# A change to a kernel

A Trainium2 kernel in raw Bass for eight cores. Each change is traced through the code before it is run; then its result is given, and at the end why.

## The inputs

From the reference program:

~~~python
D_MODEL = 2048
BATCH = 4
SEQ = 2048
DEPTH = 2
DEC_BATCH = 32
DEC_SEQ = 1
PAST_LEN = 16384
MIX_WIDTH = D_MODEL
ATTN_WIDTH = MIX_WIDTH // 2
GM_WIDTH = MIX_WIDTH - ATTN_WIDTH
HEAD_DIM = 64
N_HEADS = ATTN_WIDTH // HEAD_DIM
N_KV_HEADS = N_HEADS // 4
GQA_GROUP = N_HEADS // N_KV_HEADS
WINDOW = 128
ROPE_THETA = 10000.0
CHUNK = 128
GM_HEADS = 8
GM_HD = GM_WIDTH // GM_HEADS
D_FF = 11 * D_MODEL // 4
CONV_W = 3
KV_WIDTH = N_KV_HEADS * HEAD_DIM
IN_COLS = ATTN_WIDTH + 2 * KV_WIDTH + 2 * GM_WIDTH
EPS = 1e-6
NEG = -1e30
def setup_inputs(seed: int = 0) -> dict:
    key = jax.random.key(seed)
    ks = jax.random.split(key, 24)
    nrm = lambda k, shape, s: jax.random.normal(k, shape, dtype=jnp.float32) * s
    D = D_MODEL
    return {
        "x_prompt": nrm(ks[0], (BATCH, SEQ, D), 1.0),
        "x_sample": nrm(ks[1], (DEC_BATCH, DEC_SEQ, D), 1.0),
        "cache_k": nrm(ks[2], (DEPTH, DEC_BATCH, WINDOW, N_KV_HEADS, HEAD_DIM), 1.0),
        "cache_v": nrm(ks[3], (DEPTH, DEC_BATCH, WINDOW, N_KV_HEADS, HEAD_DIM), 1.0),
        "state_conv": nrm(ks[4], (DEPTH, DEC_BATCH, CONV_W - 1, D_FF), 1.0),
        "c_prompt": nrm(ks[5], (BATCH, D), 1.0),
        "c_sample": nrm(ks[6], (DEC_BATCH, D), 1.0),
        "w_ada": nrm(ks[7], (DEPTH, D, 6 * D), 0.3 * D ** -0.5),
        "b_ada": nrm(ks[8], (DEPTH, 6 * D), 0.02),
        "g_norm1": 1.0 + nrm(ks[9], (DEPTH, D), 0.02),
        "g_norm2": 1.0 + nrm(ks[10], (DEPTH, D), 0.02),
        "w_in": nrm(ks[11], (DEPTH, D, IN_COLS), D ** -0.5),
        "gm_gain": 1.0 + nrm(ks[12], (DEPTH, GM_WIDTH), 0.02),
        "gm_ws": nrm(ks[13], (DEPTH, GM_HEADS, CHUNK, CHUNK), CHUNK ** -0.5),
        "gm_bs": 1.0 + nrm(ks[14], (DEPTH, GM_HEADS, CHUNK), 0.02),
        "sinks": nrm(ks[15], (DEPTH, N_HEADS), 1.0),
        "w_out": nrm(ks[16], (DEPTH, MIX_WIDTH, D), MIX_WIDTH ** -0.5),
        "w_gate": nrm(ks[17], (DEPTH, D, D_FF), D ** -0.5),
        "w_up": nrm(ks[18], (DEPTH, D, D_FF), D ** -0.5),
        "conv_w": nrm(ks[19], (DEPTH, CONV_W, D_FF), CONV_W ** -0.5),
        "conv_b": nrm(ks[20], (DEPTH, D_FF), 0.02),
        "w_down": nrm(ks[21], (DEPTH, D_FF, D), D_FF ** -0.5),
        "g_final": 1.0 + nrm(ks[22], (D,), 0.02),
    }
~~~

## The kernel

This version passes the check below. Parts that the changes do not touch are left out, as marked.

~~~python
import contextlib
import numpy as np
import concourse.bass as bass
import concourse.mybir as mybir
from concourse.bass_utils import run_bass_kernel_spmd
F32 = mybir.dt.float32
BF16 = mybir.dt.bfloat16
AF = mybir.ActivationFunctionType
ALU = mybir.AluOpType
AX = mybir.AxisListType
D = 2048
NCH = 16
DFF = 5632
NFF = 44
SG = 4
C0 = 124
X0 = 252
PC = 1408
HW = PC - C0 + SG
XW = PC - X0 + SG
PAST = 16384
# ... lines 22 to 28 stand in the diff
    return list(zip(cut[:-1], cut[1:]))
TABLE = [("cT", 80), ("b", 192), ("g", 80), ("cw", 264), ("cb", 88), ("sk", 32), ("skr", 4), ("w00", 16), ("flag", 1),
# ... lines 31 to 45 left out
def slab_list():
    out = [("ada", 0, j) for j in FIRST]
# ... lines 48 to 61 stand in the diff
            if fc >= 4 and fc % 2 == 0:
                out += [("dn", l, fc // 4 - 1, (fc % 4) // 2)]
# ... lines 64 to 69 left out
SLABS = slab_list()
SLAB = {k: s for s, k in enumerate(SLABS)}
class Counts:
    def __init__(self, nc, es, noted):
        self.nc, self.es, self.noted = nc, es, noted
# ... lines 75 to 80 left out
    def up(self, name, key=None, by=1):
        sem = self.sem(name)
        self.n[name] += by
        self.now[name, key] = self.n[name]
        return sem, by
    def at(self, name, key=None):
        sem = self.sem(name)
# ... lines 88 to 99 stand in the diff
    return home, before
def emit(nc, es, noted):
    def din(name, shape):
        return nc.dram_tensor(name, list(shape), F32, kind="ExternalInput").ap()
    def dout(name, shape):
        return nc.dram_tensor(name, list(shape), F32, kind="ExternalOutput").ap()
    w_all = din("w_all", [len(SLABS), 128, 4096])
    x0_d = din("x0", [128, NCH, X0 - C0])
    x_d = din("x", [128, NCH, XW])
# ... lines 109 to 114 left out
    wsT_d = din("wsT", [2, 128, 8 * 128])
    gain_d = din("gain", [2, 1024])
# ... lines 117 to 121 left out
    gmvs_o = dout("gmvs", [2, SG, 1024])
    akeep_o = dout("akeep", [2, 128, NFF * 6])
# ... lines 124 to 135 stand in the diff
    tableb = sb("tableb_s", [128, TABBW], BF16)
    scT = sb("scT", [128, NCH, 5], BF16)
# ... lines 138 to 141 left out
    eps = sb("eps", [128, 1])
    sacc = sb("sacc", [128, NCH, SG])
# ... lines 144 to 149 stand in the diff
    def tabb(name, a=0, b=None):
        o, w = TABB[name]
        return tableb[:, o + a:o + (w if b is None else b)]
    ident, ones, mean = tabb("ident"), tabb("ones"), tabb("mean")
    bank = [es.enter_context(nc.psum_tensor("P%d" % i, [128, 512], F32)) for i in range(8)]
# ... lines 155 to 157 left out
    busy = [("banks", None)] * 8
    at_bank = {}
    def nxt():
        b = turn[0]
        turn[0] = (b + 1) % around[0]
        return b
    home, before = slab_homes(noted)
    nth = [1 + home[:s].count(home[s]) for s in range(len(SLABS))]
    finished = [0]
    def done(s, name, key):
        T.now["order", s] = finished[0]
        T.now["done", s] = (name, key)
        finished[0] += 1
# ... lines 171 to 176 stand in the diff
    def slab(s, k):
        return ring[home[s]][:, :].rearrange("p (k n) -> p k n", k=k)
    hc = lambda g: g - C0
    xc = lambda g: g - X0
    def pe_ada(l, j):
        s = SLAB["ada", l, j]
        b = nxt()
        at_bank["ada", l, j] = b
        pe_slab(s)
        pe.wait_ge(*at(*busy[b]))
        v = slab(s, 16)
        for q in range(2):
            for c in range(NCH):
                ins = pe.matmul(bank[b][:, q * 8:q * 8 + 5], v[:, c, q * 128:(q + 1) * 128], scT[:, c, :], start=(c == 0),
                                stop=(c == NCH - 1))
        ins.then_inc(*up("ada_mm", (l, j)))
        done(s, "ada_mm", (l, j))
        busy[b] = ("ada_add", (l, j))
    def dve_ada(l, j):
        b = at_bank["ada", l, j]
        dve.wait_ge(*at("ada_mm", (l, j)))
        dve.tensor_tensor(out=modT[:, l, 2 * j:2 * j + 2, :],
                          in0=bank[b][:, 0:16].rearrange("p (q n) -> p q n", q=2)[:, :, 0:5],
                          in1=tab("b", l * 96 + 2 * j, l * 96 + 2 * j + 2).unsqueeze(2).to_broadcast([128, 2, 5]),
                          op=ALU.add).then_inc(*up("ada_add", (l, j)))
    def dve_gain(l, pi):
        off = 16 if pi == 0 else 64
# ... lines 204 to 229 left out
        for name, key in ready:
# ... lines 231 to 248 left out
        busy[q] = ("nrm_sqrt", (nm, n))
# ... lines 250 to 265 left out
        for name, key in h_free:
# ... lines 267 to 302 left out
        for name, key in h_free:
# ... lines 304 to 318 left out
    def prologue():
# ... lines 320 to 349 left out
        def dve_pair(k):
# ... lines 351 to 355 left out
            for n in range(nt):
# ... lines 357 to 364 left out
                src = x0[:, ch:ch + 2, :] if a < X0 else xT[:, ch:ch + 2, xc(a):xc(b)]
# ... lines 366 to 394 left out
        def pe_side():
            pe.wait_ge(*at("scT"))
            pe.wait_ge(*at("tableb_in"))
            around[0] = 4
            for k, j in enumerate(FIRST):
                pe_ada(0, j)
                if k < 4:
                    for n in range(nt):
                        pe_mean(nt * k + n)
            around[0] = 8
# ... lines 405 to 415 left out
        def dve_side():
            dve.memset(sacc[:, :, :], 0.0).then_inc(*up("banks"))
            dve.memset(eps[:, :], EPS).then_inc(*up("eps"))
            dve.wait_ge(*at("table_in"))
            dve.tensor_scalar(out=nsk[:, :], in0=tab("sk"), scalar1=-1.0, scalar2=None, op0=ALU.mult).then_inc(*up("nsk", 0))
            dve.tensor_scalar(out=nskr[:, :], in0=tab("skr"), scalar1=-1.0, scalar2=None, op0=ALU.mult).then_inc(
                *up("nsk", 1))
            for j in FIRST[:FREE]:
                dve_ada(0, j)
            for n in range(nt):
                norm_dve_root(nm, n)
            for k in range(8):
                for j in FIRST[max(2 * k, FREE):2 * k + 2]:
                    dve_ada(0, j)
                dve_pair(k)
        def pool_side():
            pool.dma_start(out=tableb[:, :], in_=tableb_d).then_inc(*up("tableb_in", None, 16))
# ... lines 433 to 438 stand in the diff
        kb0, qb0, o0 = L["kb"], L["qb"], L["o0"]
        qh = 128 * qb0 - 4
        NK = 11 - kb0
        kvs = list(range(kb0, 11)) + ["small"]
        qs = list(range(qb0, 11)) + ["small"]
        nq = len(qs)
        WX = PC + SG - o0
        offs = [0]
        def mem(name, shape, dt=F32):
            size = int(np.prod(shape[1:])) * (4 if dt == F32 else 2)
            t = place("%s_%d" % (name, l), offs[0], shape, dt)
            offs[0] += -(-size // 32) * 32
            return t
# ... lines 452 to 455 left out
        kb = [mem("kb%d" % i, [128, 128], BF16) for i in range(2)]
# ... lines 457 to 471 left out
        o_out = offs[0]
        PT = [mem("PT%d" % i, [128, 8, 128], BF16) for i in range(2)]
# ... lines 474 to 481 stand in the diff
            if b != "small":
                return b - 1
            return 10 + l + (1 if kind == "q" else 0)
        def rows(b):
            return 8 if b == "small" else 128
        def pe_kv(p, n):
# ... lines 488 to 494 left out
            pe.wait_ge(*at(*busy[q]))
            v = slab(s, 16)
            if p == 0 and b == "small":
                pe.wait_ge(*at("h_small", l))
# ... lines 499 to 536 left out
        def pe_qtr(p, n):
# ... lines 538 to 541 left out
            src = qb[n % 2]
# ... lines 543 to 612 left out
        def pe_values(p, n):
# ... lines 614 to 630 left out
            else:
                pe.wait_ge(*at("p_T", (l, p, n, 0)))
                pe.wait_ge(*at("p_Td", (l, p, n, 1)))
                for i in range(2):
                    for par in range(2):
                        for kc in range(2):
                            ins = pe.matmul(bank[q][64 * par:64 * par + 64, i * 256:(i + 1) * 256],
                                            V[:, qs[n] - 1 - kb0 + kc, i * 64:(i + 1) * 64],
                                            PT[i][:, par * 4 + kc * 2:par * 4 + kc * 2 + 2, :], start=(kc == 0),
# ... lines 640 to 645 stand in the diff
                pe_slab(SLAB["kv", l, p])
                for t in range(len(kvs) + 1):
# ... lines 648 to 653 left out
                for t in range(nq + 4):
                    if t < nq:
                        pe_q(p, t)
                    if 0 <= t - 2 < nq:
# ... lines 658 to 663 stand in the diff
                        pe_ada(0, ada[8 * p + t - 1][2])
                    if 0 <= t - 2 < nq:
                        pe_scores(p, t - 2)
            around[0] = 8
        def act_exp(p, n):
            if qs[n] == "small":
# ... lines 670 to 672 left out
                act.activation(out=Ps[:, :], in_=bank[q][0:64, 0:136], func=AF.Exp, bias=s[0:64, 1, 0:1], scale=0.125,
                               accum_out=s[0:64, 3, 0:1]).then_inc(*up("exp", (l, p, n, 1)))
# ... lines 675 to 715 left out
        def act_o(p, n):
# ... lines 717 to 719 left out
            src = bank[q][:, 0:512].rearrange("p (c n) -> p c n", c=4)
            if b == "small":
                src = bank[q][:, 0:32].rearrange("p (c n) -> p c n", c=4)
# ... lines 723 to 726 left out
            else:
                act.activation(out=actA[:, 4 * p:4 * p + 4, ac(128 * b):ac(128 * b) + 128], in_=src,
                               func=AF.Copy).then_inc(*up("o_T", (l, p, n)))
        def act_kv(p, n):
# ... lines 731 to 735 left out
            if b in (10, "small"):
                f = vf if b == 10 else vs_
                act.activation(out=f[0:R, :], in_=bank[q][0:R, 128:256], func=AF.Copy).then_inc(*up("v_f32", (l, p, n)))
            act.activation(out=dst, in_=bank[q][0:R, 128:256], func=AF.Copy).then_inc(*up("v_copy", (l, p, n)))
        def act_kT(p, n):
# ... lines 741 to 743 left out
            act.wait_ge(*at("k_tr", (l, p, n)))
# ... lines 745 to 750 stand in the diff
            for p in range(2):
                if p:
                    act.wait_ge(*at("pv_mm", (l, p - 1, nq - 1)))
# ... lines 754 to 759 left out
                for t in range(nq + 4):
                    if 0 <= t - 3 < nq:
                        act_exp(p, t - 3)
                    if 0 <= t - 2 < nq:
# ... lines 764 to 769 stand in the diff
            x = src.rearrange("p (h a f) -> p h a f", h=nh, a=2)
            cb = tab("cos", ri * 32, ri * 32 + 32)[0:R, :].unsqueeze(1).to_broadcast([R, 2 * nh, 32])
# ... lines 772 to 778 left out
            dve.tensor_tensor(out=b[:, :, 1, :], in0=x[:, :, 0, :], in1=sn, op=ALU.mult).then_inc(*up("rope_t", key))
            dve.wait_ge(*at("rope_t", key))
            return dve.tensor_tensor(out=dst, in0=a, in1=tb[0:R, 0:64 * nh], op=ALU.add)
        def dve_small_h():
            dve.wait_ge(*at("h_act", (nm, len(TILES[nm]) - 1, 3)))
# ... lines 784 to 829 left out
        def dve_small_q(p):
            n = nq - 1
            q = at_bank["qtr", p, n]
            src = bankb[q][0:64, 0:64].rearrange("p (i r) -> p i r", i=2)
# ... lines 834 to 880 left out
        def dve_pnorm(p, n):
            for i in (1,) if qs[n] == "small" else range(2):
# ... lines 883 to 888 left out
                dve.tensor_tensor(out=s[0:R, 5, 0:w], in0=s[0:R, 3, 0:w], in1=s[0:R, 4, 0:w], op=ALU.add).then_inc(
# ... lines 890 to 897 left out
        def dve_pT(p, n):
# ... lines 899 to 902 left out
            if n:
                dve.wait_ge(*at("pv_mm", (l, p, n - 1)))
            else:
# ... lines 906 to 911 stand in the diff
            dve.memset(Qz[:, :, :], 0.0).then_inc(*up("Qz_zero", l))
            for p in range(2):
# ... lines 914 to 917 left out
                for t in range(nq + 4):
# ... lines 919 to 926 left out
                    if 0 <= t - 3 < nq:
# ... lines 928 to 936 stand in the diff
                elif l:
                    pool.wait_ge(*at("down_mm", (0, 10, 15, 2)))
                    pool.wait_ge(*at("keep_out", 0))
                pool.dma_start(out=cK[:, :, :].rearrange("p k n -> p (k n)"), in_=ckT_d[l, p]).then_inc(
                    *up("cache_in", (l, p, 0), 16))
                pool.dma_start(out=cV[:, :, :].rearrange("p k n -> p (k n)"), in_=cv_d[l, p]).then_inc(
                    *up("cache_in", (l, p), 16))
# ... lines 944 to 949 stand in the diff
                sp.wait_ge(*at("k_f32", (l, p, n10)))
                sp.dma_start(out=kwin_o[l, :, cols], in_=kf[:, :]).then_inc(*up("kv_out", (l, p, 0), 16))
                sp.wait_ge(*at("v_f32", (l, p, n10)))
                sp.dma_start(out=vwin_o[l, :, cols], in_=vf[:, :]).then_inc(*up("kv_out", (l, p, 1), 16))
                sp.wait_ge(*at("k_f32", (l, p, nsm)))
                sp.dma_start(out=kws_o[l, :, 127, cols], in_=ks_[4:8, :]).then_inc(*up("kv_out", (l, p, 2), 16))
# ... lines 956 to 962 stand in the diff
        dve.wait_ge(*at(*wait))
        ins = dve.scalar_tensor_tensor(out=xT[:, m, xc(a):xc(a) + p], in0=bank[b][:, 0:p],
                                       scalar=modT[:, l, gate + m, 0:1], in1=xT[:, m, xc(a):xc(a) + p], op0=ALU.mult,
                                       op1=ALU.add)
        if z == PC + SG:
            ins = dve.tensor_copy(out=sacc[:, m, :], in_=bank[b][:, p:w])
        ins.then_inc(*up(*mark))
    def dve_samples(l, gate, wait, key):
        dve.wait_ge(*at(*wait))
        dve.tensor_tensor(out=sacc[:, :, :], in0=sacc[:, :, :], in1=modT[:, l, gate:gate + 16, 1:5], op=ALU.mult).then_inc(
            *up("x_s1", key))
        dve.wait_ge(*at("x_s1", key))
        dve.tensor_tensor(out=xT[:, :, xc(PC):xc(PC) + SG], in0=xT[:, :, xc(PC):xc(PC) + SG], in1=sacc[:, :, :],
                          op=ALU.add).then_inc(*up("x_s2", key))
    def pe_out(l, kind, act_of, order, tiles, extra):
        seen = []
        o0 = LAYER[l]["o0"]
        for n, (j, ti) in enumerate(order):
# ... lines 981 to 986 left out
            for mi in range(4):
# ... lines 988 to 990 left out
                pe.wait_ge(*at(*busy[b]))
# ... lines 992 to 994 left out
                ins.then_inc(*up("out_mm", (l, kind, m, ti)))
# ... lines 996 to 1064 stand in the diff
                pe_slab(s)
            v = slab(s, 16)
            for ti, (a, z) in enumerate(tiles):
                q = nxt()
                at_bank["u", h, ti] = q
                pe.wait_ge(*at(*busy[q]))
                for c in range(NCH):
                    ins = pe.matmul(bank[q][:, 0:z - a], v[:, c, (h % 2) * 128:(h % 2) * 128 + 128], hT[:, c, hc(a):hc(z)],
                                    start=(c == 0), stop=(c == NCH - 1))
# ... lines 1074 to 1081 stand in the diff
                at_bank["sg", h, x] = q
                pe.wait_ge(*at(*busy[q]))
# ... lines 1084 to 1180 stand in the diff
            for h in range(8):
# ... lines 1182 to 1204 stand in the diff
            for n in [NG - 1, NG - 2] + list(range(NG - 2)):
                b = groups[n]
# ... lines 1207 to 1211 left out
                else:
                    ins = dve.scalar_tensor_tensor(out=Gall[:, :, n, :], in0=Gall[:, :, n, :], scalar=rstd[:, n, 1:2],
                                                   in1=gain[:, :].rearrange("p (h c) -> p h c", h=8), op0=ALU.mult,
# ... lines 1215 to 1237 stand in the diff
                for m in range(16):
                    dve_into_x(l, 32, m, at_bank["og", m, ti], *tiles[ti], ("out_mm", (l, "og", m, ti)),
# ... lines 1240 to 1242 left out
                if ti:
                    norm_dve_root(nm2, ti - 1)
                    norm_dve_apply(nm2, ti - 1, [("u_mm", (l, 7, 2))])
# ... lines 1246 to 1269 stand in the diff
        f0 = L["f0"]
        fw = lambda g: g - f0
        tiles = pairs(L["fcut"])
# ... lines 1273 to 1306 left out
        def pe_side():
            for fc in range(NFF):
# ... lines 1309 to 1311 left out
                dn = downs(fc)
# ... lines 1313 to 1385 left out
            dve_into_x(l, 80, m, at_bank["dn", g, m, ti], *tiles[ti], ("down_mm", (l, g, m, ti)),
                       ("down_add", (l, g, m, ti)))
# ... lines 1388 to 1410 left out
        def dve_side():
# ... lines 1412 to 1423 left out
            for fc in range(NFF):
                dn = downs(fc)
# ... lines 1426 to 1474 left out
        def pool_side():
            for key in SLABS[SLAB["gu", l, 0]:SLAB["dn", l, 10, 1] + 1]:
                pool_slab(SLAB[key])
        def sp_side():
# ... lines 1479 to 1481 left out
            sp.wait_ge(*at("state_in", l))
            sp.dma_start(out=skeep_o[l], in_=st[:, 1, :, :].rearrange("p f s -> p (f s)")).then_inc(
                *up("keep_out", (l, 0), 16))
            for k in range(4):
                sp.dma_start(out=kws_o[l, k, 0:127, :], in_=cache_k[l, k, 1:128, :]).then_inc(*up("keep_out", (l, 1, k), 16))
                sp.dma_start(out=vws_o[l, k, 0:127, :], in_=cache_v[l, k, 1:128, :]).then_inc(*up("keep_out", (l, 2, k), 16))
            sp.wait_ge(*at("akeep", (l, NFF - 1)))
            sp.dma_start(out=akeep_o[l], in_=akeep[:, :, :].rearrange("p f s -> p (f s)")).then_inc(*up("keep_out", l, 16))
            if l == 1:
                for n, (a, z) in enumerate(tiles):
                    for c4 in range(4):
                        sp.wait_ge(*at("fin_y", (n, c4)))
                        sp.dma_start(out=y_o[:, 4 * c4:4 * c4 + 4, a - f0:z - f0],
                                     in_=xT[:, 4 * c4:4 * c4 + 4, xc(a):xc(z)]).then_inc(*up("y_out", (n, c4), 16))
                sp.wait_ge(*at("y_out", (2, 3)))
                sp.wait_ge(*at("keep_out", 1))
# ... lines 1498 to 1510 stand in the diff
    first = bass.Bass("TRN2", target_bir_lowering=False)
    with contextlib.ExitStack() as es:
        noted = emit(first, es, None)
# ... lines 1514 to 1524 left out
def _slab(key, w):
    kind, l = key[0], key[1]
# ... lines 1527 to 1558 left out
    for s, key in enumerate(SLABS):
# ... lines 1560 to 1580 left out
    def putb(name, a, rows=128):
# ... lines 1582 to 1601 left out
        bi, half = ci // 2, ci % 2
# ... lines 1603 to 1643 left out
    R = res.results
# ... lines 1645 to 1653 left out
        bi, half = ci // 2, ci % 2
# ... lines 1655 to 1671 left out
~~~

## The check

Each version is built for the chip and then run in the instruction-level simulator with its race detector on. The run must end, and the outputs must be finite and agree with the reference within bounds. A version can fail by a data race, a semaphore race, a deadlock, NaN or inf, wrong values, a read of memory that it has not written, or a refusal by the build. The simulator fills memory that was never written with NaN and refuses most reads of bytes that still belong to an earlier tile.

## Change 1, to the kernel above

~~~diff
--- before.py
+++ after.py
@@ -22,7 +22,9 @@
 EPS = 1e-6
 NEG = -1e30
 NS = 4
+FAR = 2
 REGION = 48000
+AWAY = 3
 LAYER = [dict(kb=1, qb=2, o0=252, n0=252, f0=254, cut=[252, 639, 1026, 1412], fcut=[254, 639, 1026, 1412]),
          dict(kb=2, qb=3, o0=382, n0=382, f0=384, cut=[382, 727, 1070, 1412], fcut=[384, 727, 1070, 1412])]
 def pairs(cut):
@@ -48,14 +50,12 @@
     for l in range(2):
         rest = [("ada", 0, j) for j in range(16, 48)] if l == 0 else []
         for p in range(2):
-            out += [("kv", l, p), ("q", l, p, 0), ("q", l, p, 1)]
+            out += [("kv", l, p), ("q", l, p, 0), ("q", l, p, 1), ("gv", l, p, 0), ("gv", l, p, 1)]
             out += rest[8 * p:8 * p + 8]
-        out += [("oa", l, j) for j in range(4)]
-        for ps in range(2):
-            out += [("gv", l, ps, 0), ("gv", l, ps, 1)]
-            out += rest[16 + 4 * ps:20 + 4 * ps]
         for i in range(4):
-            out += [("u", l, i)] + rest[24 + 2 * i:26 + 2 * i]
+            out += [("u", l, i)] + rest[16 + i:17 + i]
+        for j in range(4):
+            out += [("oa", l, j)] + rest[20 + 3 * j:23 + 3 * j]
         out += [("og", l, j) for j in range(4)]
         for fc in range(NFF):
             out += [("gu", l, fc)]
@@ -88,12 +88,21 @@
         return sem, (self.noted[name, key] if self.noted is not None else 1)
 def slab_homes(noted):
     home, before = [], []
-    inside = [None] * NS
-    for s in range(len(SLABS)):
+    inside = [None] * (NS + 2 * FAR)
+    for s, key in enumerate(SLABS):
+        l, homes = key[1], range(NS)
+        if key in [("gu", 0, 0), ("gu", 1, 0)]:
+            inside[NS:NS + FAR] = [s] * FAR
+        elif key in [("kv", 0, 0), ("kv", 1, 0)]:
+            inside[NS + FAR:] = [s] * FAR
+        elif SLAB["gu", l, 2] <= s < SLAB["dn", l, 10, 0]:
+            homes = range(NS + FAR)
+        elif SLAB["kv", l, 0] < s < SLAB["u", l, 0]:
+            homes = list(range(NS)) + [NS + FAR, NS + FAR + 1]
         if noted is None:
             q = s % NS
         else:
-            q = min(range(NS), key=lambda i: -1 if inside[i] is None else noted["order", inside[i]])
+            q = min(homes, key=lambda i: -1 if inside[i] is None else noted["order", inside[i]])
         home.append(q)
         before.append(inside[q])
         inside[q] = s
@@ -124,12 +133,15 @@
     skeep_o = dout("skeep", [2, 128, NFF * 4])
     kws_o = dout("kws", [2, 4, 128, 256])
     vws_o = dout("vws", [2, 4, 128, 256])
+    x_keep = nc.dram_tensor("x_keep", [128, NCH - AWAY, XW], F32, kind="Internal").ap()
     T = Counts(nc, es, noted)
     up, at = T.up, T.at
     pe, act, dve, pool, sp = nc.tensor, nc.scalar, nc.vector, nc.gpsimd, nc.sync
     def sb(name, shape, dt=F32):
         return es.enter_context(nc.sbuf_tensor(name, list(shape), dt))
+    x_at = -(-nc.sbuf_base // 32) * 32
     xT = sb("xT", [128, NCH, XW])
+    print("XT", x_at, xT)
     hT = sb("hT", [128, NCH, HW], BF16)
     ring = [sb("ring%d" % i, [128, 4096], BF16) for i in range(NS)]
     table = sb("table_s", [128, TABW])
@@ -144,6 +156,12 @@
     stage0 = -(-nc.sbuf_base // 32) * 32
     def place(name, off, shape, dt=F32):
         return nc.alloc_sbuf_tensor_at(name, list(shape), dt, offset=stage0 + off)
+    ring += [place("far%d" % i, 22432 + 8192 * i, [128, 4096], BF16) for i in range(FAR)]
+    def place_away(name, off, shape, dt=F32):
+        size = int(np.prod(shape[1:])) * (4 if dt == F32 else 2)
+        assert off + size <= (NCH - AWAY) * XW * 4
+        return nc.alloc_sbuf_tensor_at(name, list(shape), dt, offset=x_at + AWAY * XW * 4 + off)
+    ring += [place_away("away%d" % i, 8192 * i, [128, 4096], BF16) for i in range(FAR)]
     def tab(name, a=0, b=None):
         o, w = TAB[name]
         return table[:, o + a:o + (w if b is None else b)]
@@ -171,6 +189,8 @@
     def pool_slab(s):
         if before[s] is not None:
             pool.wait_ge(*(at(*noted["done", before[s]]) if noted is not None else at("ada_mm", 0)))
+        if home[s] >= NS + FAR and before[s] == SLAB["kv", 1, 0]:
+            pool.wait_ge(*at("x_kept", 2))
         pool.dma_start(out=ring[home[s]][:, :], in_=w_all[s]).then_inc(T.sem("slab%d_in" % home[s]), 16)
     def pe_slab(s):
         pe.wait_ge(T.sem("slab%d_in" % home[s]), 16 * nth[s])
@@ -433,6 +453,31 @@
             for j in FIRST:
                 pool_slab(SLAB["ada", 0, j])
         sp_side(), pe_side(), act_side(), dve_side(), pool_side()
+    ACTA = 29440
+    def mixing_memory(l):
+        groups = list(range(LAYER[l]["kb"], 11)) + ["s"]
+        NG = len(groups)
+        off = [8192 * FAR]
+        def mem(name, shape, dt=F32):
+            size = int(np.prod(shape[1:])) * (4 if dt == F32 else 2)
+            t = place_away("%s_%d" % (name, l), off[0], shape, dt)
+            off[0] += -(-size // 32) * 32
+            return t
+        M = dict(groups=groups, NG=NG, ggf=mem("ggf", [128, 1024]), ggs=mem("ggs", [SG, 1024]), gain=mem("gain_t", [128, 1024]),
+                 wraw=mem("wraw", [128, 8, 128]))
+        M["rows"] = off[0] // (4 * XW)
+        M.update(wm=mem("wm", [128, 8, 128], BF16), junk=mem("junk", [128, 512], BF16), ssq=mem("ssq", [128, NG, 2]),
+                 rstd=mem("rstd", [128, NG, 2]), wsd=mem("wsd", [SG, 8, SG], BF16),
+                 Gall=mem("Gall", [128, 8, NG, 128], BF16))
+        def gelu(ps, n):
+            b = groups[n]
+            if b == "s":
+                return M["ggs"][0:SG, ps * 512:ps * 512 + 512]
+            if b == 10:
+                return M["ggf"][:, ps * 512:ps * 512 + 512]
+            return M["Gall"][:, 4 * ps:4 * ps + 4, n, :]
+        M["gelu"] = gelu
+        return M
     def attention(l):
         nm = (l, 0)
         L = LAYER[l]
@@ -474,8 +519,10 @@
         offs[0], o_end = o_out, offs[0]
         kf, ks_, vf, vs_ = [mem("st_" + c, [128, 128]) for c in ("kf", "ks", "vf", "vs")]
         offs[0] = o_end
-        actA = mem("actA", [128, 8, WX], BF16)
-        assert offs[0] <= REGION, offs[0]
+        assert offs[0] <= ACTA, offs[0]
+        actA = place("actA_%d" % l, ACTA, [128, 8, WX], BF16)
+        M = mixing_memory(l)
+        NG = M["NG"]
         ac = lambda g: g - o0
         ada = [("ada", 0, j) for j in range(16, 32)] if l == 0 else []
         def rope_index(kind, b):
@@ -640,6 +687,25 @@
                                             stop=(kc == 1))
             ins.then_inc(*up("pv_mm", (l, p, n)))
             busy[q] = ("o_T", (l, p, n))
+        def pe_gv(ps, n):
+            b = M["groups"][n]
+            R = SG if b == "s" else 128
+            q = nxt()
+            at_bank["gv", ps, n] = q
+            pe.wait_ge(*at(*busy[q]))
+            g0 = hc(PC) if b == "s" else hc(128 * b)
+            for half in range(2):
+                s = SLAB["gv", l, ps, half]
+                if n == 0:
+                    pe_slab(s)
+                v = slab(s, 8)
+                for c in range(8):
+                    ins = pe.matmul(bank[q][0:R, :], hT[:, 8 * half + c, g0:g0 + R], v[:, c, :],
+                                    start=(half == 0 and c == 0), stop=(half == 1 and c == 7))
+                if n == NG - 1:
+                    done(s, "gv_mm", (l, ps, n))
+            ins.then_inc(*up("gv_mm", (l, ps, n)))
+            busy[q] = ("gv_gelu", (l, ps, n))
         def pe_side():
             around[0], turn[0] = 6, 0
             for p in range(2):
@@ -658,6 +724,8 @@
                         pe_qtr(p, t - 2)
                     if 0 <= t - 4 < nq:
                         pe_values(p, t - 4)
+                    if 0 <= t - 3 < NG:
+                        pe_gv(p, t - 3)
                     if 0 <= t - 3 < nq:
                         pe_ptr(p, t - 3)
                     if ada and 1 <= t <= 8:
@@ -745,6 +813,15 @@
             dst = ksm[:, :, :] if b == "small" else KT[:, :, (b - kb0) * 128:(b - kb0 + 1) * 128]
             act.activation(out=dst, in_=bankb[q][:, 0:256].rearrange("p (i n) -> p i n", i=2)[:, :, 0:R],
                            func=AF.Copy).then_inc(*up("k_T", (l, p, n)))
+        def act_gelu(ps, n):
+            R = SG if M["groups"][n] == "s" else 128
+            act.wait_ge(*at("gv_mm", (l, ps, n)))
+            if l and n == ps == 0:
+                act.wait_ge(*at("x_kept", 2))
+            src = bank[at_bank["gv", ps, n]][0:R, :]
+            if M["groups"][n] not in (10, "s"):
+                src = src.rearrange("p (h c) -> p h c", h=4)
+            act.activation(out=M["gelu"](ps, n), in_=src, func=AF.Gelu_apprx_tanh).then_inc(*up("gv_gelu", (l, ps, n)))
         def act_side():
             if l:
                 act.wait_ge(*at("keep_out", 0))
@@ -764,6 +841,8 @@
                         act_qT(p, t - 2)
                     if 0 <= t - 4 < nq:
                         act_o(p, t - 4)
+                    if 0 <= t - 3 < NG:
+                        act_gelu(p, t - 3)
                     if 0 <= t - 3 < nq:
                         act_pT(p, t - 3)
         def dve_rope(key, src, dst, nh, R, ri):
@@ -906,6 +985,20 @@
                 dve.wait_ge(*at("kv_out", (l, p)))
             dve.tensor_copy(out=PT[1][:, :, :].rearrange("p c n -> p (c n)"), in_=bankb[q][:, :]).then_inc(
                 *up("p_Td", (l, p, n, 1)))
+        def dve_gv(ps, n):
+            b = M["groups"][n]
+            R = SG if b == "s" else 128
+            g = M["gelu"](ps, n)
+            flat = b in (10, "s")
+            dve.wait_ge(*at("gv_gelu", (l, ps, n)))
+            if n == ps == 0:
+                dve.memset(M["ssq"][:, :, :], 0.0).then_inc(*up("gv_zero", l))
+                dve.wait_ge(*at("gv_zero", l))
+            else:
+                dve.wait_ge(*at("gv_ssq", (l, ps, n - 1) if n else (l, ps - 1, NG - 1)))
+            o = M["junk"][0:R, :] if flat else M["junk"][0:R, :].rearrange("p (h c) -> p h c", h=4)
+            dve.scalar_tensor_tensor(out=o, in0=g, scalar=1.0, in1=g, op0=ALU.mult, op1=ALU.mult,
+                                     accum_out=M["ssq"][0:R, n, ps:ps + 1]).then_inc(*up("gv_ssq", (l, ps, n)))
         def dve_side():
             if l:
                 dve.wait_ge(*at("keep_out", 0))
@@ -928,9 +1021,11 @@
                         dve_pT(p, t - 3)
                     if ada and 1 <= t <= 8:
                         dve_ada(0, ada[8 * p + t - 1][2])
+                    if 0 <= t - 3 < NG:
+                        dve_gv(p, t - 3)
         def pool_side():
             for p in range(2):
-                for key in [("kv", l, p), ("q", l, p, 0), ("q", l, p, 1)]:
+                for key in [("kv", l, p), ("q", l, p, 0), ("q", l, p, 1), ("gv", l, p, 0), ("gv", l, p, 1)]:
                     pool_slab(SLAB[key])
                 if p:
                     pool.wait_ge(*at("pv_mm", (l, p - 1, nq - 1)))
@@ -944,6 +1039,11 @@
                 for key in ada[8 * p:8 * p + 8]:
                     pool_slab(SLAB[key])
         def sp_side():
+            sp.wait_ge(*at("h_small", l))
+            if l:
+                sp.wait_ge(*at("x_kept", 2))
+            sp.dma_start(out=M["wraw"][:, :, :].rearrange("p h n -> p (h n)"), in_=wsT_d[l]).then_inc(*up("gm_in", (l, 0), 16))
+            sp.dma_start(out=M["gain"][:, :], in_=gain_d[l:l + 1, :].to_broadcast([128, 1024])).then_inc(*up("gm_in", l, 16))
             for p in range(2):
                 n10, nsm = len(kvs) - 2, len(kvs) - 1
                 cols = slice(128 * p, 128 * p + 128)
@@ -956,7 +1056,7 @@
                 sp.wait_ge(*at("v_f32", (l, p, nsm)))
                 sp.dma_start(out=vws_o[l, :, 127, cols], in_=vs_[4:8, :]).then_inc(*up("kv_out", (l, p), 16))
         pe_side(), act_side(), dve_side(), pool_side(), sp_side()
-        return actA, qs
+        return actA, qs, M
     def dve_into_x(l, gate, m, b, a, z, wait, mark):
         w = z - a
         p = w - SG if z == PC + SG else w
@@ -996,69 +1096,25 @@
                 busy[b] = ("out_add", (l, kind, m, ti))
             done(s, "out_mm", (l, kind, m, ti))
             extra(n)
-    def out_attention(l, actA, nq):
-        tiles = pairs(LAYER[l]["cut"])
-        order = [(j, ti) for j in range(4) for ti in range(3)]
-        def pe_side():
-            for p in range(2):
-                pe.wait_ge(*at("o_T", (l, p, nq - 1)))
-            pe_out(l, "oa", lambda k, a, z: actA[:, k, a:z], order, tiles, lambda n: None)
-        def dve_side():
-            dve.wait_ge(*at("ada_add", (l, 23)))
-            dve.wait_ge(*at("ada_add", (l, 16)))
-            if l == 1:
-                dve.wait_ge(*at("h_act", ((1, 0), 2, 3)))
-            for j, ti in order:
-                for mi in range(4):
-                    m = 4 * j + mi
-                    dve_into_x(l, 32, m, at_bank["oa", m, ti], *tiles[ti], ("out_mm", (l, "oa", m, ti)),
-                               ("out_add", (l, "oa", m, ti)))
-            dve_samples(l, 32, ("out_add", (l, "oa", 15, 2)), (l, "oa"))
-        def pool_side():
-            for j in range(4):
-                pool_slab(SLAB["oa", l, j])
-        pe_side(), dve_side(), pool_side()
-    def gated_mlp(l, nm2):
+    def gated_mlp(l, nm2, actA, nq, M):
         L = LAYER[l]
         gb0, qb0, o0 = L["kb"], L["qb"], L["o0"]
         nh = 128 * qb0 - o0
-        groups = list(range(gb0, 11)) + ["s"]
-        NG = len(groups)
+        groups, NG = M["groups"], M["NG"]
         WX = PC + SG - o0
         ac = lambda g: g - o0
         tiles = pairs(L["cut"])
         ada = [("ada", 0, j) for j in range(32, 48)] if l == 0 else []
-        chunk = -(-2 * WX // 32) * 32
-        head = NG * 256
-        Gall = place("Gall_%d" % l, 2 * chunk, [128, 8, NG, 128], BF16)
-        A = [place("A%d_%d" % (h, l), chunk * h if h < 2 else 2 * chunk + head * (h - 2), [128, WX], BF16)
-             for h in range(8)]
-        off = [2 * chunk + head * 8]
-        def mem(name, shape, dt=F32):
-            size = int(np.prod(shape[1:])) * (4 if dt == F32 else 2)
-            t = place("%s_%d" % (name, l), off[0], shape, dt)
-            off[0] += -(-size // 32) * 32
-            return t
-        wm = mem("wm", [128, 8, 128], BF16)
-        gain = mem("gain_t", [128, 1024])
-        ggf = mem("ggf", [128, 1024])
-        ggs = mem("ggs", [SG, 1024])
-        wraw = place("wraw_%d" % l, off[0] - 8192, [128, 8, 128])
-        junk = mem("junk", [128, 512], BF16)
-        ssq = mem("ssq", [128, NG, 2])
-        rstd = mem("rstd", [128, NG, 2])
-        wsd = mem("wsd", [SG, 8, SG], BF16)
-        assert off[0] <= REGION
+        A = [place("A%d_%d" % (h, l), -(-2 * WX // 32) * 32 * h, [128, WX], BF16) for h in range(8)]
+        wm, gain, ggf, ggs, wraw, ssq, rstd, wsd, Gall = (M[k] for k in ("wm", "gain", "ggf", "ggs", "wraw", "ssq", "rstd",
+                                                                       "wsd", "Gall"))
+        AHEAD = 3
+        rows = AWAY + M["rows"]
         banks_s = [list(range(qb0, qb0 + 4)), list(range(qb0 + 4, qb0 + 8)), list(range(qb0 + 8, 11))]
+        order_a = [(j, ti) for j in range(4) for ti in range(3)]
+        order_g = [(j, ti) for ti in range(3) for j in range(4)]
         def grows(b):
             return SG if b == "s" else 128
-        def gelu_to(ps, n):
-            b = groups[n]
-            if b == "s":
-                return ggs[0:SG, ps * 512:ps * 512 + 512]
-            if b == 10:
-                return ggf[:, ps * 512:ps * 512 + 512]
-            return Gall[:, 4 * ps:4 * ps + 4, n, :]
         def pe_u(h):
             s = SLAB["u", l, h // 2]
             if h % 2 == 0:
@@ -1074,8 +1130,8 @@
                 ins.then_inc(*up("u_mm", (l, h, ti)))
                 busy[q] = ("u_gelu", (l, h, ti))
             done(s, "u_mm", (l, h, 2))
-            if ada:
-                pe_ada(0, ada[8 + h][2])
+            if ada and h % 2:
+                pe_ada(0, ada[h // 2][2])
         def pe_spatial(h):
             for x, blocks in enumerate(banks_s):
                 q = nxt()
@@ -1084,97 +1140,83 @@
                 for k, b in enumerate(blocks):
                     o = bank[q][:, k * 128:(k + 1) * 128]
                     pe.matmul(o, sel(h), tabb("bs", l * 128, l * 128 + 128)[0:8, :], start=True, stop=False)
-                    ins = pe.matmul(o, Gall[:, h, b - gb0, :], wm[:, h, :], start=False, stop=True)
+                    ins = pe.matmul(o, M["Gall"][:, h, b - gb0, :], M["wm"][:, h, :], start=False, stop=True)
                 if x == 2:
                     o = bank[q][:, 256:256 + nh]
                     pe.matmul(o, sel(h), tabb("bs", l * 128 + 128 - nh, l * 128 + 128)[0:8, :], start=True, stop=False)
-                    pe.matmul(o, Gall[:, h, 0, :], wm[:, h, 128 - nh:128], start=False, stop=True)
+                    pe.matmul(o, M["Gall"][:, h, 0, :], M["wm"][:, h, 128 - nh:128], start=False, stop=True)
                     o = bank[q][:, 264:264 + SG]
                     pe.matmul(o, sel(h), tabb("bs", l * 128, l * 128 + 1)[0:8, :].to_broadcast([8, SG]), start=True,
                               stop=False)
-                    ins = pe.matmul(o, Gall[0:SG, h, NG - 1, :], wsd[:, h, :], start=False, stop=True)
+                    ins = pe.matmul(o, M["Gall"][0:SG, h, NG - 1, :], M["wsd"][:, h, :], start=False, stop=True)
                 ins.then_inc(*up("sg_mm", (l, h, x)))
                 busy[q] = ("sg_gate", (l, h, x))
         def pe_side():
-            for ps in range(2):
-                for n, b in enumerate(groups):
-                    R = grows(b)
-                    q = nxt()
-                    at_bank["gv", ps, n] = q
-                    pe.wait_ge(*at(*busy[q]))
-                    g0 = hc(PC) if b == "s" else hc(128 * b)
-                    for half in range(2):
-                        s = SLAB["gv", l, ps, half]
-                        if n == 0:
-                            pe_slab(s)
-                        v = slab(s, 8)
-                        for c in range(8):
-                            ins = pe.matmul(bank[q][0:R, :], hT[:, 8 * half + c, g0:g0 + R], v[:, c, :],
-                                            start=(half == 0 and c == 0), stop=(half == 1 and c == 7))
-                        if n == NG - 1:
-                            done(s, "gv_mm", (l, ps, n))
-                    ins.then_inc(*up("gv_mm", (l, ps, n)))
-                    busy[q] = ("gv_gelu", (l, ps, n))
-                    if ada and n % 2 == 1 and n < 8:
-                        pe_ada(0, ada[4 * ps + n // 2][2])
-            for h in range(9):
-                if h < 8:
-                    pe_u(h)
-                if h == 1:
+            for t in range(8 + AHEAD):
+                if t < 8:
+                    pe_u(t)
+                if t == AHEAD:
                     pe.wait_ge(*at("gv_norm", (l, NG - 3)))
                     pe.wait_ge(*at("gv_cast", (l, NG - 2)))
                     pe.wait_ge(*at("wsd", l))
                     pe.wait_ge(*at("wm", l))
-                if h:
-                    pe_spatial(h - 1)
-            pe.wait_ge(*at("sg_gate", (l, 7, 2)))
-            order = [(j, ti) for ti in range(3) for j in range(4)]
-            def beside(n):
+                if t >= AHEAD:
+                    pe_spatial(t - AHEAD)
+            def beside_a(n):
+                if ada and n % 3 == 2:
+                    for k in range(3):
+                        pe_ada(0, ada[4 + 3 * (n // 3) + k][2])
+            def beside_g(n):
                 if n == 7:
                     norm_pe(nm2, 0)
-            pe_out(l, "og", lambda k, a, z: A[k][:, a:z], order, tiles, beside)
+            for p in range(2):
+                pe.wait_ge(*at("o_T", (l, p, nq - 1)))
+            pe_out(l, "oa", lambda k, a, z: actA[:, k, a:z], order_a, tiles, beside_a)
+            pe.wait_ge(*at("sg_gate", (l, 7, 2)))
+            pe_out(l, "og", lambda k, a, z: A[k][:, a:z], order_g, tiles, beside_g)
             norm_pe(nm2, 1)
             norm_pe(nm2, 2)
         def sel(h):
             return ident[0:8, h:h + 1].to_broadcast([8, 128])
         def act_side():
-            for ps in range(2):
-                for n, b in enumerate(groups):
-                    R = grows(b)
-                    q = at_bank["gv", ps, n]
-                    act.wait_ge(*at("gv_mm", (l, ps, n)))
-                    if ps == 0 and b == 10:
-                        act.wait_ge(*at("wm", l))
-                    g = gelu_to(ps, n)
-                    src = bank[q][0:R, :]
-                    if b not in (10, "s"):
-                        src = src.rearrange("p (h c) -> p h c", h=4)
-                    act.activation(out=g, in_=src, func=AF.Gelu_apprx_tanh).then_inc(*up("gv_gelu", (l, ps, n)))
             act.wait_ge(*at("gv_sum", l))
             act.activation(out=rstd[:, :, 1], in_=rstd[:, :, 0], func=AF.Sqrt, bias=eps[:, 0:1],
                            scale=1.0 / 1024).then_inc(*up("gv_sqrt", l))
-            for n in (NG - 1, NG - 2):
-                R = grows(groups[n])
-                act.wait_ge(*at("gv_norm", (l, n)))
-                f = ggf if groups[n] == 10 else ggs
-                act.activation(out=Gall[0:R, :, n, :], in_=f[0:R, :].rearrange("p (h c) -> p h c", h=8),
-                               func=AF.Copy).then_inc(*up("gv_cast", (l, n)))
             for h in range(8):
+                if h == 1:
+                    for n in (NG - 1, NG - 2):
+                        R = grows(groups[n])
+                        act.wait_ge(*at("gv_norm", (l, n)))
+                        f = ggf if groups[n] == 10 else ggs
+                        act.activation(out=Gall[0:R, :, n, :], in_=f[0:R, :].rearrange("p (h c) -> p h c", h=8),
+                                       func=AF.Copy).then_inc(*up("gv_cast", (l, n)))
                 for ti, (a, z) in enumerate(tiles):
                     act.wait_ge(*at("u_mm", (l, h, ti)))
-                    if h >= 2 and ti == 0:
-                        act.wait_ge(*at("sg_mm", (l, h - 2, 2)))
-                    elif ti == 0:
-                        act.wait_ge(*at("out_mm", (l, "oa", 15, 2)))
+                    if h == ti == 0:
+                        act.wait_ge(*at("pv_mm", (l, 1, nq - 1)))
                     act.activation(out=A[h][:, ac(a):ac(z)], in_=bank[at_bank["u", h, ti]][:, 0:z - a],
                                    func=AF.Gelu_apprx_tanh).then_inc(*up("u_gelu", (l, h, ti)))
             for n in range(3):
-                ready = [("out_add", (l, "og", 15, n))] + ([("x_s2", (l, "og"))] if n == 2 else [("gm_out", (l, NG - 2))])
+                ready = [("out_add", (l, "og", 15, n))] + ([("x_s2", (l, "og"))] if n == 2 else [])
                 norm_act_stats(nm2, n, ready)
                 norm_act_root(nm2, n)
                 norm_act_apply(nm2, n, [("u_mm", (l, 7, 2))] if n == 0 else [])
+        def dve_gate(h):
+            for x, blocks in enumerate(banks_s):
+                q = at_bank["sg", h, x]
+                dve.wait_ge(*at("sg_mm", (l, h, x)))
+                dve.wait_ge(*at("u_gelu", (l, h, 2)))
+                if blocks:
+                    c0, c1 = ac(128 * blocks[0]), ac(128 * blocks[-1] + 128)
+                    ins = dve.tensor_tensor(out=A[h][:, c0:c1], in0=bank[q][:, 0:c1 - c0], in1=A[h][:, c0:c1], op=ALU.mult)
+                if x == 2:
+                    dve.tensor_tensor(out=A[h][:, 0:nh], in0=bank[q][:, 256:256 + nh], in1=A[h][:, 0:nh], op=ALU.mult)
+                    ins = dve.tensor_tensor(out=A[h][:, ac(PC):ac(PC) + SG], in0=bank[q][:, 264:264 + SG],
+                                            in1=A[h][:, ac(PC):ac(PC) + SG], op=ALU.mult)
+                ins.then_inc(*up("sg_gate", (l, h, x)))
         def dve_side():
-            m = 0
+            dve.wait_ge(*at("gv_ssq", (l, 1, NG - 1)))
+            dve.tensor_tensor(out=rstd[:, :, 0], in0=ssq[:, :, 0], in1=ssq[:, :, 1], op=ALU.add).then_inc(*up("gv_sum", l))
             dve.wait_ge(*at("gm_in", l))
             dve.tensor_tensor(out=wm[:, :, :], in0=wraw[:, :, :], in1=tabb("tri").unsqueeze(1).to_broadcast([128, 8, 128]),
                               op=ALU.mult).then_inc(*up("wm", l))
@@ -1182,23 +1224,6 @@
                 ins = dve.tensor_scalar(out=wsd[:, h, :], in0=ident[0:SG, 0:SG],
                                         scalar1=tab("w00", l * 8 + h, l * 8 + h + 1)[0:SG, :], scalar2=None, op0=ALU.mult)
             ins.then_inc(*up("wsd", l))
-            dve.memset(ssq[:, :, :], 0.0).then_inc(*up("gv_zero", l))
-            dve.wait_ge(*at("gv_zero", l))
-            for ps in range(2):
-                for n, b in enumerate(groups):
-                    R = grows(b)
-                    g = gelu_to(ps, n)
-                    flat = b in (10, "s")
-                    dve.wait_ge(*at("gv_gelu", (l, ps, n)))
-                    o = junk[0:R, :] if flat else junk[0:R, :].rearrange("p (h c) -> p h c", h=4)
-                    if n or ps:
-                        dve.wait_ge(*at("gv_ssq", (l, ps, n - 1) if n else (l, ps - 1, NG - 1)))
-                    dve.scalar_tensor_tensor(out=o, in0=g, scalar=1.0, in1=g, op0=ALU.mult, op1=ALU.mult,
-                                             accum_out=ssq[0:R, n, ps:ps + 1]).then_inc(*up("gv_ssq", (l, ps, n)))
-                    if ada and n % 2 == 1 and n < 8:
-                        dve_ada(0, ada[4 * ps + n // 2][2])
-            dve.wait_ge(*at("gv_ssq", (l, 1, NG - 1)))
-            dve.tensor_tensor(out=rstd[:, :, 0], in0=ssq[:, :, 0], in1=ssq[:, :, 1], op=ALU.add).then_inc(*up("gv_sum", l))
             dve.wait_ge(*at("gv_sqrt", l))
             dve.reciprocal(out=rstd[:, :, 1], in_=rstd[:, :, 1]).then_inc(*up("gv_rstd", l))
             dve.wait_ge(*at("gv_rstd", l))
@@ -1215,23 +1240,26 @@
                                                    op1=ALU.mult)
                 ins.then_inc(*up("gv_norm", (l, n)))
             if ada:
-                dve_ada(0, ada[8][2])
+                dve_ada(0, ada[0][2])
             for h in range(8):
-                if ada and h < 7:
-                    dve_ada(0, ada[9 + h][2])
-                for x, blocks in enumerate(banks_s):
-                    q = at_bank["sg", h, x]
-                    dve.wait_ge(*at("sg_mm", (l, h, x)))
-                    dve.wait_ge(*at("u_gelu", (l, h, 2)))
-                    if blocks:
-                        c0, c1 = ac(128 * blocks[0]), ac(128 * blocks[-1] + 128)
-                        ins = dve.tensor_tensor(out=A[h][:, c0:c1], in0=bank[q][:, 0:c1 - c0], in1=A[h][:, c0:c1],
-                                                op=ALU.mult)
-                    if x == 2:
-                        dve.tensor_tensor(out=A[h][:, 0:nh], in0=bank[q][:, 256:256 + nh], in1=A[h][:, 0:nh], op=ALU.mult)
-                        ins = dve.tensor_tensor(out=A[h][:, ac(PC):ac(PC) + SG], in0=bank[q][:, 264:264 + SG],
-                                                in1=A[h][:, ac(PC):ac(PC) + SG], op=ALU.mult)
-                    ins.then_inc(*up("sg_gate", (l, h, x)))
+                if ada and h % 2 == 0 and h // 2 + 1 < 4:
+                    dve_ada(0, ada[h // 2 + 1][2])
+                dve_gate(h)
+            if l == 0:
+                dve.wait_ge(*at("ada_add", (l, 23)))
+            else:
+                dve.wait_ge(*at("h_act", ((1, 0), 2, 3)))
+            for n, (j, ti) in enumerate(order_a):
+                for mi in range(4):
+                    m = 4 * j + mi
+                    if ti == 0 and m in (AWAY, rows):
+                        dve.wait_ge(*at("x_back%d" % (m > AWAY), l))
+                    dve_into_x(l, 32, m, at_bank["oa", m, ti], *tiles[ti], ("out_mm", (l, "oa", m, ti)),
+                               ("out_add", (l, "oa", m, ti)))
+                if ada and n % 3 == 2:
+                    for k in range(3):
+                        dve_ada(0, ada[4 + 3 * (n // 3) + k][2])
+            dve_samples(l, 32, ("out_add", (l, "oa", 15, 2)), (l, "oa"))
             dve_gain(l, 1)
             dve.wait_ge(*at("x_s2", (l, "oa")))
             for ti in range(3):
@@ -1246,24 +1274,22 @@
             norm_dve_root(nm2, 2)
             norm_dve_apply(nm2, 2, [])
         def pool_side():
-            for ps in range(2):
-                for half in range(2):
-                    pool_slab(SLAB["gv", l, ps, half])
-                for key in ada[4 * ps:4 * ps + 4]:
-                    pool_slab(SLAB[key])
-            for i in range(4):
-                pool_slab(SLAB["u", l, i])
-                for key in ada[8 + 2 * i:10 + 2 * i]:
-                    pool_slab(SLAB[key])
-            for j in range(4):
-                pool_slab(SLAB["og", l, j])
+            for key in SLABS[SLAB["u", l, 0]:SLAB["gu", l, 0]]:
+                pool_slab(SLAB[key])
         def sp_side():
-            sp.wait_ge(*at("out_mm", (l, "oa", 15, 2)))
-            sp.dma_start(out=wraw[:, :, :].rearrange("p h n -> p (h n)"), in_=wsT_d[l]).then_inc(*up("gm_in", (l, 0), 16))
-            sp.dma_start(out=gain[:, :], in_=gain_d[l:l + 1, :].to_broadcast([128, 1024])).then_inc(*up("gm_in", l, 16))
             for n, f, o in ((NG - 1, ggs, gmvs_o), (NG - 2, ggf, gmv_o)):
                 sp.wait_ge(*at("gv_norm", (l, n)))
                 sp.dma_start(out=o[l], in_=f[:, :]).then_inc(*up("gm_out", (l, n), 16))
+            sp.wait_ge(*at("gm_out", (l, NG - 2)))
+            sp.wait_ge(*at("gv_cast", (l, NG - 2)))
+            sp.wait_ge(*at("gv_norm", (l, NG - 3)))
+            sp.wait_ge(*at("u_mm", (l, 0, 0)))
+            for m, end, done_by in ((AWAY, rows, None), (rows, NCH, ("sg_mm", (l, 7, 2)))):
+                if done_by:
+                    sp.wait_ge(*at(*done_by))
+                src = x_keep[:, m - AWAY:end - AWAY, xc(o0):XW] if l else x_d[:, m:end, :]
+                sp.dma_start(out=xT[:, m:end, xc(o0):XW] if l else xT[:, m:end, :], in_=src).then_inc(
+                    *up("x_back%d" % (m > AWAY), l, 16))
         pe_side(), act_side(), dve_side(), pool_side(), sp_side()
     def channel_mlp(l, nm2, nm_next):
         L = LAYER[l]
@@ -1498,13 +1524,16 @@
                 sp.wait_ge(*at("kv_out", (1, 1)))
                 sp.wait_ge(*at("gm_out", (1, 8)))
             else:
-                sp.wait_ge(*at("down_mm", (0, 10, 15, 2)))
+                for ti, (a, z) in enumerate(tiles):
+                    a = max(a, LAYER[1]["o0"])
+                    sp.wait_ge(*at("x_s2", (l, "dn", 10)) if ti == 2 else at("down_add", (l, 10, 15, ti)))
+                    sp.dma_start(out=x_keep[:, :, xc(a):xc(z)], in_=xT[:, AWAY:NCH, xc(a):xc(z)]).then_inc(
+                        *up("x_kept", ti, 16))
         pe_side(), act_side(), dve_side(), pool_side(), sp_side()
     prologue()
     for l in range(2):
-        actA, qs = attention(l)
-        out_attention(l, actA, len(qs))
-        gated_mlp(l, (l, 1))
+        actA, qs, M = attention(l)
+        gated_mlp(l, (l, 1), actA, len(qs), M)
         channel_mlp(l, (l, 1), (l + 1, 0))
     return T.now
 def build():
~~~

### Trace

1. Hunks in order.
- Constants FAR=2, AWAY=3. SLABS reordered: gv joins attention, oa moves after u.
- `slab_homes`: eight homes, being 0–3 ring, 4–5 far, 6–7 away.
- DRAM `x_keep`; `x_at`; a print.
- far tiles at stage offset 22432; away tiles over xT rows 3–15. `pool_slab` gains an `x_kept` wait.
- `mixing_memory`: ggf, ggs, gain, wraw, wm, junk, ssq, rstd, wsd, Gall over xT.
- actA fixed at 29440.
- `pe_gv`, `act_gelu`, `dve_gv` enter the attention loops; the gm_in loads move to attention SP.
- `out_attention` merges into `gated_mlp`: u runs three ahead of spatial, then oa, then og.
- SP restores xT through `x_back0`/`x_back1`; channel SP saves x through `x_kept`.

2. Space in the away area. XW = 1408-252+4 = 1160, a row is 4640 bytes, and 13 rows are 60320. Layer 0 has NG = 11. Two slabs take 16384; four 4096-byte tiles bring 32768; wm 34816; junk 35840; ssq 35936; rstd 36032; wsd 36096; Gall 22528 ends at 58624. This is under 60320. Its start, 13920 past `x_at`, is a multiple of 32. `x_at` is the rounded `sbuf_base` just before xT, the same rounding as `stage0`.

3. Staging. actA is 8·1160·2 = 18560, so 29440+18560 = 48000 = REGION. The new assert `offs[0] <= ACTA` is the old bound for layer 0; layer 1 has fewer blocks. A spans 8·2336 = 18688, below both far (22432–38816) and actA. Far overlaps actA, but its first filler waits for `done` of gu 0, which PE issues after every oa matmul. MATMULs complete in program order, per the Trainium skill's TensorE page, so actA has been read. The channel buffers that must stay clear of far are in omitted lines.

4. Do away writes in layer 0 precede the last read of xT? The marker `inside[NS + FAR:] = [s] * FAR` makes the first filler wait for kv(0,0) done. That PE work reads hT over blocks 1–10, so the norm has finished. `act_gelu` follows gv_mm at t=3, after all kv. The wraw and gain loads wait `h_small`, which follows `h_act` of the last tile and quarter. Ordered.

5. Layer 1 entry. Is x saved before being overwritten? SP waits `down_add (l,10,15,ti)` for tiles 0 and 1, and `x_s2 (l,"dn",10)` for tile 2, then stores columns max(a,382) to z. Three DMAs raise `x_kept` to 48; every user waits key 2, the full 48, so no partial count can satisfy it. Pool waits it for both fillers whose `before` is kv(1,0), ACT before its first gelu, SP before wraw. DVE's ssq memset follows gv_gelu(1,0,0), which carries the wait. The key `(l,"dn",10)` is created in omitted lines.

6. Restore. `M["rows"]` = 32768//4640 = 7, so rows = 10. The first DMA writes rows 3–9, away bytes 0–32480: slabs, ggf, ggs, gain, most of wraw. Its waits: `gm_out` NG-2 is the second increment of the pair, hence both outputs; `gv_cast` NG-2 follows ACT's ggs cast; `gv_norm` NG-3 is last in the list order and follows wm and the gain reads; `u_mm (l,0,0)` follows all attention slab reads. The second DMA, rows 10–15, covers wm, junk, ssq, rstd, wsd, Gall and waits `sg_mm (l,7,2)`, the last reader. Covered.

7. Consumers of restored rows. In `order_a` with ti=0, m=3 arises at j=0, mi=3 and waits x_back0; m=10 at j=2, mi=2 waits x_back1. Values are 16 in layer 0 and 32 in layer 1, one DMA each. Layer 1 restores only columns 382 onward, and its `cut` starts at 382. x_keep is written from 382 to 1412 = all of the width read. SP itself waited `x_kept` before reading it. Layer 0 reloads x_d, which is right because nothing was added to xT before oa.

8. Slab order. Layer 0 pool issues kv,q,q,gv,gv, then eight ada; then u with ada 32–35, oa with ada 36–47, og. PE uses ada[h//2] at odd h (32..35) and ada[4+3(n//3)+k] (36..47). They agree. Homes by hand: q00, q01, gv00 take ring slots holding old ada slabs; gv01 ties with away on order of kv00 and takes the ring slot; ada16, ada17 take away, ada18 follows ada16. Each waits for PE work that needs no later slab. For p=1, kv, q, q, gv, gv are freed by p=0 work before the `pv_mm (l,0,nq-1)` pool wait. No cycle.

9. Banks in attention. gv adds an allocation among six. At t, PE runs q, qtr, values, gv, ptr, ada, scores; ACT runs exp(t-3), qT, o, gelu, pT. gelu needs a gv issued before ptr; pT comes after. DVE's ada precedes `dve_gv`, and PE's ada does not wait for ssq. gv reaches n=10 at t=13, the last of nq+4 = 14 trips. Drained by engines in the same trip, so no printed wait looks forward.

10. Banks in the gated part, counting from 0: u0 0–2, u1 3–5, ada0 6, u2 7,0,1, u3 2–4, ada1 5, sg0 6,7,0. sg0 waits ada_add of ada0, which DVE does before its loop. At t=7: u7, ada3, sg4; DVE does ada3 at h=4 before gate 4. ACT at h=1 waits `gv_norm`, which needs only sqrt, already issued. DVE's oa adds and trios of ada match PE's order.

11. A written early: ACT waits `pv_mm (l,1,nq-1)` instead of out_mm. Does a kv_out DMA still read a staging tile below 18688? In `dve_pT` at n=0, `kv_out (l,p)` is waited before PT, and pv follows PT. DVE's small work precedes pv as well. Closed.

12. Removed waits. `gm_out` in the norm's `ready` guarded ggf when it lay in staging; it now lies over xT, and the restore waits it. Norm scratch over actA would follow `out_add og`, hence oa. New A lies within the old A extent (21088), so the scratch meets no new reader. The removed down_mm wait on SP is subsumed by x_s2. Layer 1 pool still waits `down_mm (0,10,15,2)` before the caches, so far readers are finished.

13. Legality: the gv matmuls, gelu from PSUM, accumulating square and restore DMAs keep the operand forms of the removed code; only addresses changed. The print is inert.

14. Weighing. Every printed overwrite has a wait reaching its last reader. The riskiest new access is the restore over rows 3–9, closed by `gm_out`, `gv_cast`, `gv_norm` and `u_mm`. What remains open is far against the unprinted channel buffers, and the builder's treatment of overlapping placement. The forecast is that the version passes.

Verdict before the run: it passes the check (chance of passing: 77 in 100).

### Result

The version passed the check.

## Why change 1 passed

A near version failed with a data race:

~~~text
RaceCondition: Single-core race (core 0)
WRITE(wraw_1_21156) without proper synchronization with prior op READ(xT) which is DVE instruction #2211, but this WRITE is only synchronized with DVE instructions through #2205. The current op is SDMA packets on HWDGE queue of SP (qSPDynamicHW) engines 0,1,2,3,4,5,6,7,8,9,10,11,12,13,14,15 (#34 on engine 0).
Prior Instruction I-20829 : DVE TensorTensor out=[dt.float32@tn0_49_set:[[1552, 128], [388, 4], [1, 387]]] in=[dt.float32@xT_set+9667:[[18560, 128], [1160, 4], [1, 387]], dt.float32@rs1_52_set:[[392, 128], [0, 4], [1, 387]]] op=AluOpType.mult  update:S[nrm_t]++1
[cut]
~~~

From that version to this one:

~~~diff
--- before.py
+++ after.py
@@ -1040,5 +1040,7 @@
                     pool_slab(SLAB[key])
         def sp_side():
-            sp.wait_ge(*(at("x_kept", 2) if l else at("h_small", 0)))
+            sp.wait_ge(*at("h_small", l))
+            if l:
+                sp.wait_ge(*at("x_kept", 2))
             sp.dma_start(out=M["wraw"][:, :, :].rearrange("p h n -> p (h n)"), in_=wsT_d[l]).then_inc(*up("gm_in", (l, 0), 16))
             sp.dma_start(out=M["gain"][:, :], in_=gain_d[l:l + 1, :].to_broadcast([128, 1024])).then_inc(*up("gm_in", l, 16))
~~~

The tightest place is the layer-1 `wraw` load. `wraw` occupies bytes 28672–32768 of the away area, which starts at xT row 3, so it covers part of rows 9 and 10. `sp.wait_ge(*at("x_kept", 2))` shows only that x was saved to `x_keep`. Through `down_add` and `x_s2` it orders SP behind DVE only as far as the last adds, and after them DVE still reads xT for the layer-1 norm (likely; the message gives no key).

The near version took `x_kept` alone in layer 1. Its message names the pair: `WRITE(wraw_1_21156)` against DVE #2211, a multiply reading `xT_set+9667`, that is four rows 8–11 from column 387, with SP ordered behind DVE only through #2205. The passing version waits `sp.wait_ge(*at("h_small", l))` in both layers, where the near version waited `h_small` only in layer 0. `dve_small_h` begins with a wait for `h_act` of the last tile, quarter 3, so the norm's reads of xT lie behind it; the line that raises `h_small` is left out.

Of the other layer-1 writers, the away slabs wait for kv(1,0) to be done, and `act_gelu` follows `gv_mm`, which PE issues after kv. The rule comes from the code and the message: bytes that are saved may still have a reader.

On a chip. No chip run of this version is shown, and a pass in the simulator leaves that open.

The trace in hindsight. The forecast was right. Step 4 came nearest: the loads wait `h_small`, "which follows `h_act`", but it asked this for layer 0. Step 5 asked of layer 1 only whether x was saved, so the reader in the near version's message was not traced there.

False: step 10, `gv_norm` "needs only sqrt": DVE also waits `gm_in` and `gv_rstd` first, without closing a cycle. Step 13, restore DMAs "keep the operand forms of the removed code": the removed code held no restore and no `x_keep`.

Steps 3, 5, 11 and 12 rest partly on left-out lines (channel buffers, the `x_s2` key, small work, norm scratch). The pass settles, in the simulator, far against the channel buffers and the overlapping placement.

To carry over. When a change lays new tiles over a live buffer after saving it, check for each new writer, in each layer, both that the save is done and that the last compute read of the old data is behind a wait.
